# A change to a kernel

A Trainium2 kernel in Tile. Each change is traced through the code before it is run; then its result is given, and at the end why.

## The inputs

From the reference program:

~~~python
D_MODEL = 1024
BATCH = 1
SEQ = 256
DEPTH = 2
N_MEM = 256
HEAD_DIM = 64
N_MEM_HEADS = 4
MEM_WIDTH = N_MEM_HEADS * HEAD_DIM
CONV_WIDTH = D_MODEL - MEM_WIDTH
CONV_K = 3
N_Q_HEADS = CONV_WIDTH // HEAD_DIM
N_KV_HEADS = 4
GROUP = N_Q_HEADS // N_KV_HEADS
Q_WIDTH = N_Q_HEADS * HEAD_DIM
KV_WIDTH = N_KV_HEADS * HEAD_DIM
A_PROJ = 3 * CONV_WIDTH + MEM_WIDTH
B_PROJ = Q_WIDTH + MEM_WIDTH
WINDOW = 128
BLOCK = 128
REL_BUCKETS = 32
REL_MAX_DIST = 128
D_FF = ((8 * D_MODEL + 3 * 256 - 1) // (3 * 256)) * 256
N_A = DEPTH // 2
N_B = DEPTH - N_A
EPS = 1e-5
N_MIXERS = 2
N_ML_LAYERS = (DEPTH + 1) // 2
N_NSA_LAYERS = DEPTH // 2
RMS_EPS = 1e-6
LN_EPS = 1e-6
NEG_INF = -1e30
ML_INNER = 2 * D_MODEL
ML_HEADS = 4
ML_DH = ML_INNER // ML_HEADS
ML_CONV = 4
ML_QKV_BLK = 4
ML_NBLK = ML_INNER // ML_QKV_BLK
ML_CHUNK = 64
NSA_HEADS = 16
NSA_GROUPS = 4
NSA_HPG = NSA_HEADS // NSA_GROUPS
NSA_DK = 64
NSA_DV = 64
NSA_INNER = NSA_HEADS * NSA_DV
ROPE_DIM = NSA_DK // 4
def setup_inputs(seed=0):
    out = dict(first_inputs(seed))
    for name, value in second_inputs(seed + 1).items():
        if name != "x":
            out[name + "_2"] = value
    return out
def setup_inputs(seed=0):
    import zlib
    import numpy as np
    out = dict(_drawn_inputs(seed))
    spreads = {}
    factors = {'kv_norm': 3.934,
     'b_sinks': 6.75,
     'mem_norm': 7.967,
     'ml_conv_b_2': 3.077,
     'ml_ln_w_2': 5.395,
     'ml_skip_2': 8.0,
     'nsa_norm_2': 8.0,
     'nsa_b_gate_2': 8.0,
     'nsa_cmp_pe_2': 4.659,
     'final_norm_2': 2.957}
    for name, (base, spread) in spreads.items():
        noise = np.random.default_rng([zlib.crc32(name.encode()), seed]).standard_normal(out[name].shape)
        drawn = base * np.exp(spread * noise) if base else spread * noise
        out[name] = __import__('jax').numpy.asarray(drawn.astype(out[name].dtype))
    for name, factor in factors.items():
        out[name] = (out[name] * factor).astype(out[name].dtype)
    return out
~~~

## The kernel

This version passes the check below. Parts that the changes do not touch are left out, as marked.

~~~python
from contextlib import ExitStack
import numpy as np
import concourse.bass as bass
import concourse.tile as tile
from concourse import mybir
from concourse.masks import make_identity
from concourse._compat import with_exitstack
F32 = mybir.dt.float32
F32R = mybir.dt.float32r
AF = mybir.ActivationFunctionType
OP = mybir.AluOpType
AX = mybir.AxisListType
P = 128
S = 256
D = 1024
# ... lines 16 to 24 stand in the diff
    return out
def _phase_b(name, layer, nk, rows=None):
    rows = np.arange(nk * P) if rows is None else rows
    out = []
    for h in range(2):
        for i in range(nk // 2):
# ... lines 31 to 36 stand in the diff
    c = _blocks("a_w_in", 0, np.arange(1536, 2304))
    q = _blocks("a_w_in", 0, np.arange(2304, 2560))
# ... lines 39 to 54 left out
def _swa_blocks():
    k = _blocks("w_kv", None, np.arange(256))
    q = _blocks("b_w_q", 0, np.arange(768))
    m = _blocks("b_w_q", 0, np.arange(768, 1024))
# ... lines 59 to 67 stand in the diff
    return (3584 + 3 * h + b).reshape(-1)
def _nsa_blocks():
    def f(a, n):
        return _blocks("nsa_w_in_2", 0, np.arange(a, a + n))
    q, kc, vc = f(0, 1024), f(1024, 256), f(1280, 256)
    ks, kw, z = f(1536, 256), f(2048, 256), f(2560, 1024)
    gate = [("nsa_w_in_2", 0, _nsa_gate_cols())]
    first = kc + vc + ks + kw + gate
# ... lines 76 to 81 left out
def stream():
# ... lines 83 to 89 left out
    first, kk, rest = _swa_blocks()
    out += _phase_a(first[0])
    out += [("blk", b, 0) for b in kk[0]]
# ... lines 93 to 108 stand in the diff
    ws = np.zeros((len(specs), P, 1024), np.float32)
    def mat(name, layer):
        a = inputs[name]
        return a if layer is None else a[layer]
    for t, (kind, what, i) in enumerate(specs):
        if kind == "grp":
            v = ws[t].reshape(P, 2, 4, P)
            for b, (name, layer, cols) in enumerate(what):
                w = mat(name, layer)[256 * i:256 * i + 256][:, cols]
                v[:, :, b, :len(cols)] = w.reshape(2, P, len(cols)).transpose(1, 0, 2)
        elif kind == "blk":
            name, layer, cols = what
# ... lines 121 to 126 stand in the diff
            w = mat(name, layer)[rows][:, cols]
            v[:, :, :len(cols)] = w.reshape(2, P, len(cols)).transpose(1, 0, 2)
        else:
            v = ws[t].reshape(P, 2, 2, 256)
            w = inputs[what][:, 256 * i:256 * i + 256, 256:512]
            v[...] = w.reshape(2, 2, P, 256).transpose(2, 1, 0, 3)
    return ws
_SM = {}
# ... lines 135 to 141 stand in the diff
NSM = _n
def lay_small(inputs):
    sm = np.zeros((P, NSM), np.float32)
    def put(name, a):
        o, w = _SM[name]
        a = a.reshape(a.shape[0], -1)
        sm[:a.shape[0], o:o + w] = a
    def feat(v):
        return v.reshape(-1, P).T
    put("mem_norm", feat(inputs["mem_norm"]))
    for l in range(2):
        put("mix%d" % l, feat(inputs["norm_mix"][l]))
        put("ffn%d" % l, feat(inputs["norm_ffn"][l]))
    put("kvn", feat(inputs["kv_norm"]))
    put("fin", feat(inputs["final_norm"]))
# ... lines 157 to 167 stand in the diff
    wif = inputs["ml_w_if_2"][0].reshape(3, 4, P, 4, 8)
    put("wif", wif.transpose(2, 0, 1, 3, 4))
    put("sinks", np.broadcast_to(inputs["b_sinks"][0], (P, 12)))
# ... lines 171 to 201 left out
def kernel_body(ctx, tc, ws, xn, xT0, memn, memT0, small, band, rope, gfin, gfin2,
# ... lines 203 to 207 left out
    def dbg(name, ap):
        if dump is not None and name in dump:
            nc.sync.dma_start(dump[name], ap)
# ... lines 211 to 219 stand in the diff
    def acc(name="acc"):
        return bank("acc", name, 4)
    def trb(name="trb"):
        return bank("tr", name, 2)
    def att(name="att"):
        return bank("att", name, 2)
    def chunk(name, dt=F32):
        return cp.tile([P, 260], dt, tag="c", name=name)[:, :S]
    def col(name, w=1):
        return sm.tile([P, w], F32, tag="s%d" % w, name=name)
    def load_w():
        t = cur[0]
        cur[0] += 1
        raw = wp.tile([P, 1024], F32, tag="raw", name="raw")
        nc.sync.dma_start(raw, ws[t])
        hi = wp.tile([P, 1024], F32R, tag="hi", name="hi")
        lo = wp.tile([P, 1024], F32R, tag="lo", name="lo")
        nc.scalar.activation(hi, raw, AF.Copy)
        nc.vector.tensor_tensor(lo, raw, hi, op=OP.subtract)
        return specs[t][0], hi, lo
    smt = const.tile([P, NSM], F32, name="smt")
    def sv(name, i=0, n=1, rows=P):
        o = _SM[name][0]
        return smt[:rows, o + i:o + i + n]
# ... lines 244 to 247 left out
    ident = const.tile([P, P], F32, name="ident")
    make_identity(nc, ident)
    def split(src, name, gain=None):
        hi = chunk(name + "h", F32R)
        lo = chunk(name + "l", F32R)
# ... lines 253 to 260 left out
        hi = big.tile([P, 8, S], F32R, tag="xth", name="xth", bufs=2)
        lo = big.tile([P, 8, S], F32R, tag="xtl", name="xtl", bufs=2)
# ... lines 263 to 270 left out
    def transpose_x(src, tt, half, todo):
        pt = trb("xtp")
        for c in range(4):
            kc = 4 * half + c
            nc.tensor.transpose(pt[:, c * P:(c + 1) * P], src[:, kc * P:(kc + 1) * P], ident)
        for pair, gain in todo:
            for c in range(4):
                kc = 4 * half + c
                split_into(pair[0][:, kc, tt * P:(tt + 1) * P], pair[1][:, kc, tt * P:(tt + 1) * P],
                           pt[:, c * P:(c + 1) * P], gain[:, kc:kc + 1])
    def sumsq(src, half, ss, scale=1.0):
# ... lines 282 to 284 left out
    def rsq(ss, eps):
        v = col("var")
        nc.vector.tensor_tensor(v, ss[:, 0:1], ss[:, 1:2], op=OP.add)
        nc.vector.tensor_scalar(v, v, 1.0 / D, eps, op0=OP.mult, op1=OP.add)
        s = col("std")
# ... lines 290 to 295 stand in the diff
        for tt in range(2):
            nc.tensor.transpose(pt[:, tt * P:(tt + 1) * P], cols2[tt].to_broadcast([P, P]), ident)
        rb = wk.tile([P, S], F32, tag="rb", name="rb", bufs=2)
        nc.scalar.activation(rb, pt[:, :S], AF.Copy)
        rb8 = None
        if scale8:
            rb8 = wk.tile([P, S], F32, tag="rb8", name="rb8", bufs=2)
            nc.scalar.activation(rb8, pt[:, :S], AF.Copy, scale=0.125)
        return rb, rb8
    def mm3(o, lh, ll, rh, rl, start, stop):
# ... lines 306 to 311 stand in the diff
            kind, hi, lo = load_w()
            assert kind == "grp"
            for k2 in range(2):
                kc = 2 * i + k2
# ... lines 316 to 322 left out
    def proj_blk(pair, kinds, evac):
        for kd in kinds:
            kind, hi, lo = load_w()
            assert kind == "blk"
            a = acc()
            for kc in range(8):
# ... lines 329 to 334 stand in the diff
        for i in range(ntile):
            tiles.append(load_w())
        def one(i, tt):
            _, hi, lo = tiles[i]
            for k2 in range(2):
                kc = 2 * i + k2
                lh, ll = lhs(kc)
                o = k2 * 512
                s = slice(tt * P, tt * P + P)
                nc.tensor.matmul(accs[tt][:, :n], lh[:, s], hi[:, o:o + n], start=kc == 0, stop=False)
                nc.tensor.matmul(accs[tt][:, :n], lh[:, s], lo[:, o:o + n], start=False, stop=False)
                nc.tensor.matmul(accs[tt][:, :n], ll[:, s], hi[:, o:o + n], start=False,
                                 stop=kc == 2 * ntile - 1)
# ... lines 348 to 353 stand in the diff
            evac(tt, accs[tt][:, :n])
    x = [big.tile([P, D], F32, tag="x%d" % tt, name="x%d" % tt) for tt in range(2)]
    def residual(lhs, ntile, after):
        for h in range(2):
            def ev(tt, p, h=h):
                xs = x[tt][:, 512 * h:512 * h + 512]
# ... lines 360 to 365 stand in the diff
            self.pair = xt_pair()
            self.todo = [(self.pair, gain)]
            if gain2 is not None:
# ... lines 369 to 391 left out
    for kc in range(8):
# ... lines 393 to 395 left out
    for tt in range(2):
# ... lines 397 to 401 left out
    mrb, _ = bcast_row(mr)
# ... lines 403 to 406 left out
        for hh in range(2):
# ... lines 408 to 412 left out
    accs = [acc() for _ in range(4)]
    for i in range(4):
        _, hi, lo = load_w()
# ... lines 416 to 429 left out
    for tt in range(2):
# ... lines 431 to 434 left out
    for kc in range(8):
        split_into(nm0.pair[0][:, kc], nm0.pair[1][:, kc], xti[:, kc], sv("mix0", kc))
    for tt in range(2):
# ... lines 438 to 441 left out
    def softmax_tail(pr, sums, extra=None):
        rs = col("rs", 2)
# ... lines 444 to 455 stand in the diff
            for hh in range(2):
# ... lines 457 to 471 stand in the diff
            lg = pl.rearrange("p (h k) -> p h k", h=2)
            nc.vector.tensor_reduce(mx, lg, axis=AX.X, op=OP.max, negate=True)
            for hh in range(2):
# ... lines 475 to 481 stand in the diff
                v = MV[kb, l][:, (2 * b + hh) * 64:(2 * b + hh) * 64 + 64]
                nc.tensor.matmul(po[64 * hh:64 * hh + 64, :S], v, pts[kb][:, hh], start=kb == 0, stop=kb == 1)
        yT[6 + b] = split(po[:, :S], "ym")
    yT = [None] * 8
    tmp = {}
    def ev_a(kd, p):
        k, i = kd
# ... lines 489 to 495 stand in the diff
            nc.gpsimd.tensor_tensor(c, c, nm0.rb, op=OP.mult)
            tmp["c"] = c
        elif k == "u":
# ... lines 499 to 501 left out
            w = [sv("aconv", tap * 6 + i) for tap in range(3)]
            nc.scalar.activation(cv, v, AF.Copy, scale=w[2])
            nc.vector.scalar_tensor_tensor(cv[:, 1:], v[:, :S - 1], w[1], cv[:, 1:], op0=OP.mult, op1=OP.add)
# ... lines 505 to 517 stand in the diff
            k, i = kd
            t = chunk("ff")
            nc.vector.tensor_tensor(t, p, nm.rb, op=OP.mult)
# ... lines 521 to 529 left out
    nm = Norm(sv("ffn0", 0, 8), 1e-5)
# ... lines 531 to 540 left out
    y1 = [None] * 8
    def ev_b(kd, p):
# ... lines 543 to 550 left out
                nc.vector.tensor_tensor(KO[g][64:128], p[s], nm1.rb[s], op=OP.mult)
            return
# ... lines 553 to 579 stand in the diff
            for hh in range(2):
                h = 2 * i + hh
                nc.vector.tensor_tensor_reduce(pr[hh], lg[:, hh], bandt[h][:, S - n:], -1.0,
                                               nsink[:, h:h + 1], OP.add, OP.min, mx[:, hh:hh + 1])
                nc.scalar.activation(pr[hh], pr[hh], AF.Exp, scale=-1.0, bias=mx[:, hh:hh + 1],
                                     accum_out=sums[:, hh:hh + 1])
            es = col("es", 2)
            nc.vector.tensor_tensor(es, mx, sv("sinks", 2 * i, 2), op=OP.add)
# ... lines 588 to 601 stand in the diff
        b = chunk("band")
        nc.sync.dma_start(b, band[:, h])
        bandt.append(b)
    gft = big.tile([P, D], F32, tag="gf", name="gft", bufs=1)
    nc.sync.dma_start(gft, gfin.to_broadcast([P, D]))
    first, kk, rest = _swa_blocks()
    proj_a(nm1.pair, first[1], ev_b)
    proj_blk(nm1.pair2, kk[1], ev_b)
    def ev_v(tt, p):
# ... lines 611 to 620 stand in the diff
    nml = Norm(gml, 1e-5, final=True)
    ffn(1, nm, nml)
# ... lines 623 to 649 stand in the diff
    nc.gpsimd.memset(ones4, 1.0)
    mskT = const.tile([P, S], F32, name="mskT")
    nc.gpsimd.memset(mskT, 0.0)
    nc.gpsimd.affine_select(out=mskT[:, 0:P], in_=mskT[:, 0:P], compare_op=OP.is_ge, fill=NEG, base=0,
                            pattern=[[1, P]], channel_multiplier=-1)
    mskN = const.tile([P, S], F32, name="mskN")
    nc.gpsimd.memset(mskN, 0.0)
    nc.gpsimd.affine_select(out=mskN[:, P:S], in_=mskN[:, P:S], compare_op=OP.is_ge, fill=NEG, base=0,
                            pattern=[[-1, P]], channel_multiplier=1)
    xin = [None] * 16
    xc = [None] * 16
# ... lines 661 to 695 stand in the diff
            a = chunk("xin")
            nc.vector.tensor_tensor(a, p, nml.rb, op=OP.mult)
            cv = chunk("xc")
            w = [sv("mconv", tap * 16 + c) for tap in range(4)]
            nc.scalar.activation(cv, a, AF.Copy, scale=w[3])
            for d in range(1, 4):
                nc.vector.scalar_tensor_tensor(cv[:, d:], a[:, :S - d], w[3 - d], cv[:, d:],
                                               op0=OP.mult, op1=OP.add)
# ... lines 704 to 723 stand in the diff
        rt = chunk("rt")
        nc.gpsimd.memset(rt, 0.0)
        row = [chunk("row")[0:4] for i in range(5)]
        ip, xf, e, lf, bc = row
        nc.vector.tensor_scalar(ip, pr[0:4, 0:S], sv("bi", rows=4), None, op0=OP.add)
        nc.vector.tensor_scalar(xf, pr[0:4, S:2 * S], sv("bf", rows=4), None, op0=OP.add)
        nc.vector.scalar_tensor_tensor(e, xf, -1.0, xf, op0=OP.mult, op1=OP.max)
        nc.scalar.activation(e, e, AF.Exp, scale=-1.0)
        nc.vector.tensor_scalar(e, e, 1.0, None, op0=OP.add)
        nc.scalar.activation(lf, e, AF.Ln)
        nc.vector.scalar_tensor_tensor(lf, xf, 0.0, lf, op0=OP.min, op1=OP.subtract)
        nc.vector.tensor_tensor_scan(bc, ones4, lf, 0.0, OP.mult, OP.add)
        nc.vector.tensor_tensor(rt[0:4], ip, bc, op=OP.subtract)
        nc.vector.tensor_tensor_scan(e, rt[0:4], rt[0:4], 0.0, OP.max, OP.max)
# ... lines 738 to 749 stand in the diff
                                RC[:, tt, 32 + t:33 + t].to_broadcast([P, P]), ident)
        w0 = chunk("w0")
        w1 = chunk("w1")
        nc.vector.tensor_tensor(w0, pm[:, 0:S], mskT, op=OP.add)
# ... lines 754 to 759 stand in the diff
        for c in range(4):
            nc.tensor.matmul(pq[:, S:S + P], kt[4 * t + c][:, P:S], xc[4 * t + c][:, P:S],
                             start=c == 0, stop=c == 3)
# ... lines 763 to 768 stand in the diff
            for h, n in enumerate((257, 256)):
                nc.tensor.matmul(pn[h][:, :n], w0[:, tt * P:(tt + 1) * P], vnat[0, t, h][:, :n],
# ... lines 771 to 778 left out
            rd = col("rd")
# ... lines 780 to 785 left out
            nc.vector.tensor_scalar(v, v, 1e-6, None, op0=OP.add)
            nc.scalar.activation(v, v, AF.Sqrt)
            nc.vector.reciprocal(v, v)
# ... lines 789 to 805 stand in the diff
                nc.scalar.activation(y, pt[:, ii * S:(ii + 1) * S], AF.Copy, scale=sv("mlw", c))
# ... lines 807 to 815 stand in the diff
        w1t.append([])
# ... lines 817 to 826 left out
    nc.gpsimd.affine_select(out=cmask, in_=cmask, compare_op=OP.is_ge, fill=NEG, base=-31,
                            pattern=[[P, 2], [-16, 16]], channel_multiplier=1)
    valid = const.tile([P, 1], F32, name="valid")
    nc.gpsimd.memset(valid, 1.0)
    nc.gpsimd.affine_select(out=valid, in_=valid, compare_op=OP.is_ge, fill=0.0, base=-31,
                            pattern=[[1, 1]], channel_multiplier=1)
# ... lines 833 to 838 left out
    for br in ("ks", "kw"):
# ... lines 840 to 856 left out
    yn = [None] * 8
    ptc = [None] * 4
    def rope_to(q, outs):
# ... lines 860 to 864 left out
        for o, s in outs:
            nc.vector.tensor_tensor(o, a[s], sh[s], op=OP.add)
# ... lines 867 to 891 stand in the diff
        nc.scalar.activation(KCM[0:64, :, 0], kv4, AF.Copy)
        nc.scalar.activation(KCM[64:128, :, 1], kv4, AF.Copy)
        pv = att("vcmp")
# ... lines 895 to 899 left out
        for g in range(4):
# ... lines 901 to 907 stand in the diff
                o = tt * 64 + pp * 32
                nc.tensor.matmul(pl[:, o:o + 32], qn[2 * g + pp][:, tt * P:(tt + 1) * P],
                                 KCM[:, g].rearrange("p h c -> p (h c)"), start=True, stop=True)
        sc = wk.tile([P, 2, 4, 16], F32, tag="csc", name="csc", bufs=2)
        nc.vector.tensor_tensor(sc, pl[:, 0:P].rearrange("p (t h c) -> p t h c", t=2, h=4),
                                cmask.unsqueeze(2).to_broadcast([P, 2, 4, 16]), op=OP.add)
        mx = sm.tile([P, 2, 4], F32, tag="cmx", name="cmx")
        nc.vector.tensor_reduce(mx, sc, axis=AX.X, op=OP.max)
        nc.vector.tensor_tensor(sc, sc, mx.unsqueeze(3).to_broadcast([P, 2, 4, 16]), op=OP.subtract)
        nc.scalar.activation(sc, sc, AF.Exp)
        su = sm.tile([P, 2, 4], F32, tag="csu", name="csu")
        nc.vector.tensor_reduce(su, sc, axis=AX.X, op=OP.add)
        nc.vector.reciprocal(su, su)
        nc.vector.tensor_tensor(su, su, gate[:, :, 4 * g:4 * g + 4], op=OP.mult)
# ... lines 922 to 927 stand in the diff
        ptc[g] = chunk("ptc")
# ... lines 929 to 941 stand in the diff
                for hh in range(2):
                    nc.vector.tensor_tensor_reduce(pr[hh], lg[:, hh], mskN[:, S - n:], -1.0, -NEG,
                                                   OP.add, OP.min, mx[:, hh:hh + 1])
                    nc.scalar.activation(pr[hh], pr[hh], AF.Exp, scale=-1.0, bias=mx[:, hh:hh + 1],
                                         accum_out=sums[:, hh:hh + 1])
                rs = col("rs", 2)
                nc.vector.reciprocal(rs, sums)
                h0 = 16 * (1 + b) + 2 * i
# ... lines 950 to 963 stand in the diff
        yn[i] = split(y, "yn")
    def ev_n(kd, p):
        k, i = kd
        rb = nmn.rb
        if k in ("kc", "vc"):
            for g in (2 * i, 2 * i + 1):
                s = slice(64 * (g % 2), 64 * (g % 2) + 64)
# ... lines 971 to 977 stand in the diff
            outs = []
# ... lines 979 to 982 left out
        elif k == "g":
# ... lines 984 to 986 left out
            pt = trb("gtp")
# ... lines 988 to 997 left out
        else:
            szn[i] = chunk("szn")
# ... lines 1000 to 1008 stand in the diff
        for b in range(2):
# ... lines 1010 to 1016 left out
    def last(tt, h):
        sumsq(x[tt], h, fss[tt])
        if h == 1:
            r = rsq(fss[tt], 1e-6)
            for hh in range(2):
                xs = x[tt][:, 512 * hh:512 * hh + 512]
# ... lines 1023 to 1029 stand in the diff
    def tr(a):
        return np.ascontiguousarray(a[0].T.reshape(8, P, S).transpose(1, 0, 2))
# ... lines 1032 to 1046 left out
def kernel(**inputs):
# ... lines 1048 to 1052 left out
    for name, a in lay_inputs(inputs).items():
        arrays["in_%s_dram" % name] = a
        args.append(nc.dram_tensor("in_%s_dram" % name, a.shape, mybir.dt.from_np(a.dtype),
# ... lines 1056 to 1061 left out
~~~

## The check

Each version is built for the chip and then run in the instruction-level simulator with its race detector on. The run must end, and the outputs must be finite and agree with the reference within bounds. A version can fail by a data race, a semaphore race, a deadlock, NaN or inf, wrong values, a read of memory that it has not written, or a refusal by the build. The simulator fills memory that was never written with NaN and refuses most reads of bytes that still belong to an earlier tile. Tile gives a tile its slot at its first write; tiles of one tag take their slots in the order in which the code first writes them, while other ready work may be reordered; a deadlock over slots is found when the kernel is built.

## Change 1, to the kernel above

~~~diff
--- before.py
+++ after.py
@@ -16,9 +16,6 @@
 NEG = -1.0e30
 def _blocks(name, layer, cols):
     return [(name, layer, np.asarray(cols[i:i + P])) for i in range(0, len(cols), P)]
-def _ml_perm():
-    t, j, n = np.meshgrid(np.arange(4), np.arange(4), np.arange(128), indexing="ij")
-    return (512 * t + 4 * n + j).reshape(-1)
 def _phase_a(blocks):
     out = [("grp", blocks[:4], i) for i in range(4)]
     out += [("blk", b, 0) for b in blocks[4:]]
@@ -31,6 +28,9 @@
             out.append(("row", (name, layer, rows[i * 256:(i + 1) * 256],
                                 np.arange(512 * h, 512 * h + 512)), i))
     return out
+OUT_ORDER = [6, 7, 0, 1, 2, 3, 4, 5]
+def _phase_k(name, order):
+    return [("rowk", (name, 0, k), 0) for k in order]
 def _a_in_blocks():
     u = _blocks("a_w_in", 0, np.arange(0, 768))
     b = _blocks("a_w_in", 0, np.arange(768, 1536))
@@ -59,9 +59,8 @@
     first = m + q[0:2], [("m", 0), ("m", 1), ("q", 0), ("q", 1)]
     return first, (k, [("k", 0), ("k", 1)]), (q[2:], [("q", i) for i in range(2, 6)])
 def _ml_blocks():
-    pm = _ml_perm()
-    x = _blocks("ml_w_in_2", 0, pm)
-    z = _blocks("ml_w_in_2", 0, 2048 + pm)
+    x = _blocks("ml_w_in_2", 0, np.arange(2048))
+    z = _blocks("ml_w_in_2", 0, np.arange(2048, 4096))
     return x + z, [("x", i) for i in range(16)] + [("z", i) for i in range(16)]
 def _nsa_gate_cols():
     h, b = np.meshgrid(np.arange(16), np.arange(3), indexing="xy")
@@ -93,16 +92,16 @@
     out += [("row", ("w_kv", None, np.arange(i * 256, i * 256 + 256), np.arange(256, 512)), i)
             for i in range(4)]
     out += [("blk", b, 0) for b in rest[0]]
-    out += _phase_b("b_w_out", 0, 8)
+    out += _phase_k("b_w_out", OUT_ORDER)
     out += _phase_a(_ffn_blocks(1)[0]) + _phase_b("w_down", 1, 22)
     out += _phase_a(_ml_blocks()[0])
-    out += _phase_b("ml_w_out_2", 0, 16, _ml_perm())
+    out += _phase_k("ml_w_out_2", range(16))
     first, rest = _nsa_blocks()
     out += _phase_a(first[0])
     vcols = np.concatenate([np.arange(1792, 2048), np.arange(2304, 2560)])
     out += [("row", ("nsa_w_in_2", 0, np.arange(i * 256, i * 256 + 256), vcols), i) for i in range(4)]
     out += [("blk", b, 0) for b in rest[0]]
-    out += _phase_b("nsa_w_out_2", 0, 8)
+    out += _phase_k("nsa_w_out_2", range(8))
     return out
 def lay_stream(inputs):
     specs = stream()
@@ -121,6 +120,9 @@
             v = ws[t].reshape(P, 8, P)
             w = mat(name, layer)[:, cols]
             v[:, :, :len(cols)] = w.reshape(8, P, len(cols)).transpose(1, 0, 2)
+        elif kind == "rowk":
+            name, layer, k = what
+            ws[t] = mat(name, layer)[k * P:(k + 1) * P]
         elif kind == "row":
             name, layer, rows, cols = what
             v = ws[t].reshape(P, 2, 512)
@@ -135,7 +137,7 @@
 _n = 0
 for _name, _w in (("mem_norm", 8), ("mix0", 8), ("mix1", 8), ("ffn0", 8), ("ffn1", 8), ("kvn", 8),
                   ("fin", 8), ("mln", 8), ("nsan", 8), ("aconv", 18), ("mconv", 64), ("mcb", 16),
-                  ("mlw", 16), ("mskip", 16), ("wq", 64), ("wk", 64), ("wv", 64), ("wif", 384),
+                  ("mlw", 16), ("mskip", 16), ("wq", 64), ("wk", 64), ("wv", 64), ("wvt", 64), ("wif", 384),
                   ("sinks", 12), ("bgate", 1), ("bi", 1), ("bf", 1), ("pe", 32)):
     _SM[_name] = (_n, _w)
     _n += _w
@@ -157,11 +159,12 @@
     put("mln", feat(inputs["ml_norm_2"][0]))
     put("nsan", feat(inputs["nsa_norm_2"][0]))
     put("aconv", inputs["a_conv_w"][0].reshape(3, 6, P).transpose(2, 0, 1))
-    pm = _ml_perm()
-    put("mconv", inputs["ml_conv_w_2"][0][:, pm].reshape(4, 16, P).transpose(2, 0, 1))
-    put("mcb", feat(inputs["ml_conv_b_2"][0][pm]))
-    put("mlw", feat(inputs["ml_ln_w_2"][0][pm]))
-    put("mskip", feat(inputs["ml_skip_2"][0][pm]))
+    put("mconv", inputs["ml_conv_w_2"][0].reshape(4, 16, P).transpose(2, 0, 1))
+    put("mcb", feat(inputs["ml_conv_b_2"][0]))
+    put("mlw", feat(inputs["ml_ln_w_2"][0]))
+    put("mskip", feat(inputs["ml_skip_2"][0]))
+    wv = inputs["ml_w_v_2"][0].transpose(0, 2, 1).reshape(16, P, 4)
+    put("wvt", wv.transpose(1, 0, 2))
     for name in ("q", "k", "v"):
         w = inputs["ml_w_%s_2" % name][0].reshape(4, P, 4, 4)
         put("w" + name, w.transpose(1, 0, 2, 3))
@@ -211,9 +214,10 @@
     const = ctx.enter_context(tc.tile_pool(name="const", bufs=1))
     wp = ctx.enter_context(tc.tile_pool(name="wp", bufs=4))
     big = ctx.enter_context(tc.tile_pool(name="big", bufs=1))
-    cp = ctx.enter_context(tc.tile_pool(name="cp", bufs=66))
+    cp = ctx.enter_context(tc.tile_pool(name="cp", bufs=64))
     wk = ctx.enter_context(tc.tile_pool(name="wk", bufs=2))
     sm = ctx.enter_context(tc.tile_pool(name="sm", bufs=8))
+    dr = ctx.enter_context(tc.tile_pool(name="dr", bufs=1, space=bass.MemoryType.DRAM))
     ps = ctx.enter_context(tc.tile_pool(name="ps", bufs=1, space=bass.MemoryType.PSUM))
     def bank(tag, name, bufs):
         return ps.tile([P, 512], F32, tag=tag, name=name, bufs=bufs)
@@ -290,6 +294,9 @@
         nc.scalar.activation(s, v, AF.Sqrt)
         r = col("rst")
         nc.vector.reciprocal(r, s)
+        nc.vector.tensor_scalar(v, v, r, r, op0=OP.mult, op1=OP.mult)
+        nc.vector.tensor_scalar(v, v, -0.5, 1.5, op0=OP.mult, op1=OP.add)
+        nc.vector.tensor_tensor(r, r, v, op=OP.mult)
         return r
     def bcast_row(cols2, scale8=False):
         pt = trb("rbp")
@@ -306,6 +313,16 @@
         nc.tensor.matmul(o, lh, rh, start=start, stop=False)
         nc.tensor.matmul(o, lh, rl, start=False, stop=False)
         nc.tensor.matmul(o, ll, rh, start=False, stop=stop)
+    jobs = []
+    def tick(width=3):
+        for g in list(jobs[:width]):
+            try:
+                next(g)
+            except StopIteration:
+                jobs.remove(g)
+    def drain_to(done, width=3):
+        while not done():
+            tick(width)
     def proj_a(pair, kinds, evac):
         accs = [acc() for _ in range(4)]
         for i in range(4):
@@ -329,6 +346,7 @@
                 mm3(a[:, :S], hi[:, kc * P:kc * P + P], lo[:, kc * P:kc * P + P],
                     pair[0][:, kc], pair[1][:, kc], kc == 0, kc == 7)
             evac(kd, a[:, :S])
+            tick()
     def proj_nat(lhs, n, ntile, evac, tail):
         accs = [acc() for _ in range(2)]
         tiles = []
@@ -348,6 +366,7 @@
         for i in range(ntile - tail):
             for tt in range(2):
                 one(i, tt)
+            tick()
         for tt in range(2):
             for i in range(ntile - tail, ntile):
                 one(i, tt)
@@ -360,6 +379,35 @@
                 nc.vector.tensor_tensor(xs, p, xs, op=OP.add)
                 after(tt, h)
             proj_nat(lhs, 512, ntile, ev, min(2, ntile))
+    def residual_k(lhs, order, after, tail=2, width=3):
+        accs = [[acc() for _ in range(2)] for _ in range(2)]
+        late = []
+        n = len(order)
+        for m, kc in enumerate(order):
+            drain_to(lambda: lhs[kc] is not None, width)
+            kind, hi, lo = load_w()
+            assert kind == "rowk"
+            def one(tt, h, m=m, kc=kc, hi=hi, lo=lo):
+                s = slice(tt * P, tt * P + P)
+                c = slice(512 * h, 512 * h + 512)
+                o = accs[tt][h]
+                nc.tensor.matmul(o, lhs[kc][0][:, s], hi[:, c], start=m == 0, stop=False)
+                nc.tensor.matmul(o, lhs[kc][0][:, s], lo[:, c], start=False, stop=False)
+                nc.tensor.matmul(o, lhs[kc][1][:, s], hi[:, c], start=False, stop=m == n - 1)
+            if m < n - tail:
+                for tt in range(2):
+                    for h in range(2):
+                        one(tt, h)
+                tick(width)
+            else:
+                late.append(one)
+        for h in range(2):
+            for tt in range(2):
+                for one in late:
+                    one(tt, h)
+                xs = x[tt][:, 512 * h:512 * h + 512]
+                nc.vector.tensor_tensor(xs, accs[tt][h], xs, op=OP.add)
+                after(tt, h)
     class Norm:
         def __init__(self, gain, eps, scale8=False, gain2=None, final=False):
             self.eps, self.scale8, self.final = eps, scale8, final
@@ -444,12 +492,6 @@
         nc.vector.reciprocal(rs, sums)
         for hh in range(2):
             nc.vector.tensor_scalar(pr[hh], pr[hh], rs[:, hh:hh + 1], None, op0=OP.mult)
-    def probs(tt, n, name):
-        pl = att(name)
-        mx = col("mx", 2)
-        sums = col("sums", 2)
-        pr = [chunk("pr")[:, :n] for _ in range(2)]
-        return pl, mx, sums, pr
     def spread(pr, tt, nkb, pts):
         pt = trb("ptp")
         for kb in range(nkb):
@@ -457,15 +499,22 @@
                 o = (kb * 2 + hh) * P
                 nc.tensor.transpose(pt[:, o:o + P], pr[hh][:, kb * P:(kb + 1) * P], ident)
         for kb in range(nkb):
-            nc.scalar.activation(pts[kb][:, :, tt * P:(tt + 1) * P],
-                                 pt[:, kb * 256:kb * 256 + 256].rearrange("p (h q) -> p h q", h=2),
-                                 AF.Copy)
-    def pt_tiles():
-        return [wk.tile([P, 2, S], F32, tag="mpt%d" % kb, name="pts", bufs=2) for kb in range(2)]
+            src = pt[:, kb * 256:kb * 256 + 256].rearrange("p (h q) -> p h q", h=2)
+            dst = pts[kb]
+            if dst.shape[2] == S:
+                dst = dst[:, :, tt * P:(tt + 1) * P]
+            nc.scalar.activation(dst, src, AF.Copy)
+    def wide():
+        return wk.tile([P, 2, S], F32, tag="mpt", name="pts", bufs=6)
+    def narrow():
+        return chunk("ptn").rearrange("p (h q) -> p h q", h=2)
     def mem_attention(qT, l, b, yT):
-        pts = pt_tiles()
-        for tt in range(2):
-            pl, mx, sums, pr = probs(tt, S, "mlg")
+        prs = []
+        for tt in range(2):
+            pl = att("mlg")
+            mx, sums = col("mx", 2), col("sums", 2)
+            pr = [chunk("pr") for _ in range(2)]
+            prs.append(pr)
             for hh in range(2):
                 nc.tensor.matmul(pl[:, hh * S:(hh + 1) * S], qT[:, tt * P:(tt + 1) * P], MK[l][b][hh],
                                  start=True, stop=True)
@@ -475,7 +524,11 @@
                 nc.scalar.activation(pr[hh], lg[:, hh], AF.Exp, bias=mx[:, hh:hh + 1],
                                      accum_out=sums[:, hh:hh + 1])
             softmax_tail(pr, sums)
-            spread(pr, tt, 2, pts)
+            yield
+        pts = [wide(), wide()]
+        for tt in range(2):
+            spread(prs[tt], tt, 2, pts)
+            yield
         po = att("mpv")
         for kb in range(2):
             for hh in range(2):
@@ -489,7 +542,7 @@
         if k == "q":
             q = chunk("qm")
             nc.vector.tensor_tensor(q, p, nm0.rb8, op=OP.mult)
-            tmp["q", i] = q
+            jobs.append(mem_attention(q, 0, i, yT))
         elif k == "c":
             c = chunk("cc")
             nc.vector.tensor_tensor(c, p, nm0.rb, op=OP.mult)
@@ -505,13 +558,12 @@
             nc.vector.scalar_tensor_tensor(cv[:, 2:], v[:, :S - 2], w[0], cv[:, 2:], op0=OP.mult, op1=OP.add)
             nc.gpsimd.tensor_tensor(cv, cv, nm0.rb, op=OP.mult)
             tmp["cv"] = cv
-            if i in (2, 3):
-                mem_attention(tmp["q", i - 2], 0, i - 2, yT)
         else:
             y = chunk("yy")
             nc.vector.tensor_tensor(y, p, tmp["cv"], op=OP.mult)
             yT[i] = split(y, "yt")
     proj_a(nm0.pair, _a_in_blocks()[1], ev_a)
+    drain_to(lambda: not jobs)
     def ffn(l, nm, after):
         gT = []
         def ev(kd, p):
@@ -553,27 +605,23 @@
         q = chunk("qq")
         nc.vector.tensor_tensor(q, p, nm1.rb8, op=OP.mult)
         if k == "m":
-            tmp["q", i] = q
+            jobs.append(mem_attention(q, 1, i, y1))
         else:
             qs[i] = q
             if i > 1:
-                if i == 2:
-                    swa(0)
-                    swa(1)
-                if i == 4:
-                    mem_attention(tmp["q", 0], 1, 0, y1)
-                if i == 5:
-                    mem_attention(tmp["q", 1], 1, 1, y1)
-                swa(i)
+                jobs.append(swa(i))
     nsink = const.tile([P, 12], F32, name="nsink")
     nc.vector.tensor_scalar(nsink, sv("sinks", 0, 12), -1.0, None, op0=OP.mult)
     def swa(i):
-        pts = pt_tiles()
         g2 = [(2 * i + hh) // 3 for hh in range(2)]
+        prs = []
         for tt in range(2):
             n = P * (1 + tt)
-            pl, mx, sums, pr = probs(tt, n, "slg")
+            pl = att("slg")
             lg = pl.rearrange("p (h k) -> p h k", h=2)[:, :, :n]
+            mx, sums = col("mx", 2), col("sums", 2)
+            pr = [chunk("pr")[:, :n] for _ in range(2)]
+            prs.append(pr)
             for hh in range(2):
                 kk = (KE, KO)[hh][g2[hh]]
                 nc.tensor.matmul(lg[:, hh], qs[i][:, tt * P:(tt + 1) * P], kk[:, :n], start=True, stop=True)
@@ -588,14 +636,18 @@
             nc.scalar.activation(es, es, AF.Exp)
             nc.vector.tensor_tensor(sums, sums, es, op=OP.add)
             softmax_tail(pr, sums)
-            spread(pr, tt, 1 + tt, pts)
+            yield
+        pts = [wide(), narrow()]
+        for tt in range(2):
+            spread(prs[tt], tt, 1 + tt, pts)
+            yield
         po = att("spv")
         for hh in range(2):
             v = VN[0][:, g2[hh] * 64:g2[hh] * 64 + 64]
             nc.tensor.matmul(po[64 * hh:64 * hh + 64, :S], v, pts[0][:, hh], start=True, stop=False)
         for hh in range(2):
             v = VN[1][:, g2[hh] * 64:g2[hh] * 64 + 64]
-            nc.tensor.matmul(po[64 * hh:64 * hh + 64, P:S], v, pts[1][:, hh, P:S], start=False, stop=True)
+            nc.tensor.matmul(po[64 * hh:64 * hh + 64, P:S], v, pts[1][:, hh], start=False, stop=True)
         y1[i] = split(po[:, :S], "ys")
     bandt = []
     for h in range(12):
@@ -611,10 +663,11 @@
         VN[tt] = chunk("vn")
         nc.scalar.activation(VN[tt], p, AF.Copy, scale=nm1.r[tt])
     proj_nat(lambda kc: (nm1.pair2[0][:, kc], nm1.pair2[1][:, kc]), S, 4, ev_v, 0)
+    jobs.append(swa(0))
+    jobs.append(swa(1))
     proj_blk(nm1.pair, rest[1], ev_b)
     nm = Norm(sv("ffn1", 0, 8), 1e-5)
-    order = [6, 7, 0, 1, 2, 3, 4, 5]
-    residual(lambda kc: y1[kc], 4, nm)
+    residual_k(y1, OUT_ORDER, nm)
     dbg("x_mix1", x[0])
     gml = const.tile([P, 8], F32, name="gml")
     nc.vector.tensor_tensor(gml, sv("fin", 0, 8), sv("mln", 0, 8), op=OP.mult)
@@ -623,27 +676,50 @@
     dbg("x_b1", x[0])
     def w4(name):
         return sv(name, 0, 64).rearrange("p (t i j) -> p t i j", t=4, i=4)
-    def bc4(a, axis):
-        return a
     wif = sv("wif", 0, 384).rearrange("p (s t i g) -> p s t i g", s=3, t=4, i=4)
     AM = const.tile([P, 4, 4, 4], F32, name="am")
     t4 = const.tile([P, 4, 4, 4], F32, name="t4")
     for i in range(4):
-        a = w4("wq")[:, :, i, :].unsqueeze(3).to_broadcast([P, 4, 4, 4])
-        b = w4("wk")[:, :, i, :].unsqueeze(2).to_broadcast([P, 4, 4, 4])
+        a = w4("wk")[:, :, i, :].unsqueeze(3).to_broadcast([P, 4, 4, 4])
+        b = w4("wq")[:, :, i, :].unsqueeze(2).to_broadcast([P, 4, 4, 4])
         nc.gpsimd.tensor_tensor(AM if i == 0 else t4, a, b, op=OP.mult)
         if i:
             nc.gpsimd.tensor_tensor(AM, AM, t4, op=OP.add)
-    WF = [const.tile([P, 4, 4, 32], F32, name="wf%d" % s) for s in range(2)]
+    RA = const.tile([P, 16, 4], F32, name="ra")
+    dA = dr.tile([4, P, 16], F32, name="da")
+    nc.sync.dma_start(dA.rearrange("t n c -> n t c"), AM.rearrange("p t a b -> p t (a b)"))
+    nc.sync.dma_start(RA, dA.rearrange("t (k m) (j c) -> (m j) (t k) c", k=4, j=4))
+    WF = []
     t8 = const.tile([P, 4, 4, 8], F32, name="t8")
     for s, names in ((0, (("wq", 0), ("wk", 1))), (1, (("wv", 2),))):
-        nc.gpsimd.memset(WF[s], 0.0)
+        f = const.tile([P, 4, 4, 8], F32, name="f%d" % s)
+        first = True
         for name, src in names:
             for i in range(4):
                 a = w4(name)[:, :, i, :].unsqueeze(3).to_broadcast([P, 4, 4, 8])
                 b = wif[:, src, :, i, :].unsqueeze(2).to_broadcast([P, 4, 4, 8])
-                nc.gpsimd.tensor_tensor(t8, a, b, op=OP.mult)
-                nc.gpsimd.tensor_tensor(WF[s][:, :, :, 0:8], WF[s][:, :, :, 0:8], t8, op=OP.add)
+                nc.gpsimd.tensor_tensor(f if first else t8, a, b, op=OP.mult)
+                if not first:
+                    nc.gpsimd.tensor_tensor(f, f, t8, op=OP.add)
+                first = False
+        d = dr.tile([4, P, 32], F32, name="df%d" % s)
+        nc.sync.dma_start(d.rearrange("t n c -> n t c"), f.rearrange("p t j g -> p t (j g)"))
+        w = const.tile([P, 16, 32], F32, name="wf%d" % s)
+        nc.gpsimd.memset(w, 0.0)
+        nc.sync.dma_start(w[:, :, 0:8], d.rearrange("t (k m) (j g) -> (m j) (t k) g", k=4, j=4))
+        WF.append(w)
+    bmask = const.tile([P, 32], F32, name="bmask")
+    nc.gpsimd.memset(bmask, 1.0)
+    nc.gpsimd.affine_select(out=bmask, in_=bmask, compare_op=OP.is_ge, fill=0.0, base=0,
+                            pattern=[[-4, 32]], channel_multiplier=1)
+    nc.gpsimd.affine_select(out=bmask, in_=bmask, compare_op=OP.is_ge, fill=0.0, base=3,
+                            pattern=[[4, 32]], channel_multiplier=-1)
+    def blockdiag(r, c):
+        b = chunk("bd")[:, :P]
+        nc.gpsimd.tensor_tensor(b.rearrange("p (m j) -> p m j", j=4),
+                                bmask.unsqueeze(2).to_broadcast([P, 32, 4]),
+                                r[:, c:c + 1, :].to_broadcast([P, 32, 4]), op=OP.mult)
+        return b
     sel = const.tile([P, 32], F32, name="sel")
     nc.vector.tensor_reduce(sel, ident.rearrange("p (c r) -> p r c", c=4), axis=AX.X, op=OP.add)
     ones4 = const.tile([4, S], F32, name="ones4")
@@ -661,35 +737,39 @@
     kt = [None] * 16
     sz = [None] * 16
     vnat = {}
-    def mix4(dst, srcs, w):
-        nc.scalar.activation(dst, srcs[0], AF.Copy, scale=w[:, 0:1])
-        for j in range(1, 4):
-            nc.vector.scalar_tensor_tensor(dst, srcs[j], w[:, j:j + 1], dst, op0=OP.mult, op1=OP.add)
+    wvt = sv("wvt", 0, 64).rearrange("p (c i) -> p c i", c=16)
     def ml_head(t):
-        vts = []
-        for i in range(4):
-            v = chunk("vT")
-            mix4(v, xin[4 * t:4 * t + 4], w4("wv")[:, t, i, :])
-            vts.append(v)
-        for tt in range(2):
-            pt = trb("vtp")
-            for i in range(4):
-                nc.tensor.transpose(pt[:, i * P:(i + 1) * P], vts[i][:, tt * P:(tt + 1) * P], ident)
+        bds = [blockdiag(wvt, 4 * t + j) for j in range(4)]
+        bda = [blockdiag(RA, 4 * t + j) for j in range(4)]
+        for tt in range(2):
+            pv = att("pv")
+            for j in range(4):
+                nc.tensor.matmul(pv[:, j * P:(j + 1) * P], xin[4 * t + j][:, tt * P:(tt + 1) * P], bds[j],
+                                 start=True, stop=True)
             for h in range(2):
                 v = cp.tile([P, 260], F32, tag="c", name="vnat")
-                nc.scalar.activation(v[:, 0:256], pt[:, 256 * h:256 * h + 256], AF.Copy)
+                nc.scalar.activation(v[:, 0:256], pv[:, 256 * h:256 * h + 256], AF.Copy)
                 if h == 0:
                     nc.gpsimd.memset(v[:, 256:257], 1.0)
                 vnat[tt, t, h] = v
-        for j in range(4):
-            k = chunk("kt")
-            mix4(k, xc[4 * t:4 * t + 4], AM[:, t, j, :])
-            kt[4 * t + j] = k
+            yield
+        for jp in range(2):
+            pk = att("pk")
+            for j in (2 * jp, 2 * jp + 1):
+                c = 4 * t + j
+                o = (j % 2) * S
+                nc.tensor.matmul(pk[:, o:o + S], bda[j], xc[c], start=True, stop=True)
+                kt[c] = chunk("kt")
+                nc.scalar.activation(kt[c], pk[:, o:o + S], AF.Copy)
+            yield
         for s, src in ((0, xc), (1, xin)):
             for g in range(4):
-                nc.tensor.matmul(pg[32 * g:32 * g + 32, :S], WF[s][:, t, g, :], src[4 * t + g],
+                nc.tensor.matmul(pg[32 * g:32 * g + 32, :S], WF[s][:, 4 * t + g, :], src[4 * t + g],
                                  start=t == 0 and s == 0, stop=t == 3 and s == 1, tile_position=(0, 32 * g))
-    pg = att("gates")
+        if t == 3:
+            yield
+            yield from ml_gates()
+    pg = trb("gates")
     def ev_ml(kd, p):
         k, c = kd
         if k == "x":
@@ -704,20 +784,19 @@
             nc.scalar.activation(cv, cv, AF.Silu, bias=sv("mcb", c))
             xin[c], xc[c] = a, cv
             if c % 4 == 3:
-                ml_head(c // 4)
+                jobs.append(ml_head(c // 4))
         else:
             zt = chunk("zt")
             nc.vector.tensor_tensor(zt, p, nml.rb, op=OP.mult)
             nc.scalar.activation(zt, zt, AF.Silu)
             sz[c] = zt
-            if c == 0:
-                ml_gates()
             if c % 4 == 3:
-                ml_score(c // 4)
+                jobs.append(ml_score(c // 4))
     RC = const.tile([P, 2, P], F32, name="rc")
     def ml_gates():
         gs = chunk("gs")
         nc.vector.tensor_copy(gs, pg[:, :S])
+        yield
         pr = att("gsum")
         nc.tensor.matmul(pr[0:4, 0:S], sel[:, 0:4], gs, start=True, stop=True)
         nc.tensor.matmul(pr[0:4, S:2 * S], sel[:, 4:8], gs, start=True, stop=True)
@@ -738,12 +817,17 @@
         nc.vector.tensor_scalar(rt[32:36], e, -1.0, None, op0=OP.mult)
         nc.vector.tensor_tensor(xf, bc, e, op=OP.add)
         nc.scalar.activation(rt[64:68], xf, AF.Exp, scale=-1.0)
+        yield
+        yield
         pt = trb("rtp")
         for tt in range(2):
             nc.tensor.transpose(pt[:, tt * P:(tt + 1) * P], rt[:, tt * P:(tt + 1) * P], ident)
         nc.scalar.activation(RC, pt[:, :S].rearrange("p (t c) -> p t c", t=2), AF.Copy)
+        tmp["gates"] = True
     yml = [None] * 16
     def ml_score(t):
+        while "gates" not in tmp:
+            yield
         pm = trb("mb")
         for tt in range(2):
             nc.tensor.transpose(pm[:, tt * P:(tt + 1) * P],
@@ -754,6 +838,7 @@
         nc.vector.tensor_tensor(w1[:, :P], pm[:, P:S], mskT[:, 0:P], op=OP.add)
         nc.scalar.activation(w0, w0, AF.Exp, bias=RC[:, 0, t:t + 1])
         nc.scalar.activation(w1[:, :P], w1[:, :P], AF.Exp, bias=RC[:, 1, t:t + 1])
+        yield
         pq = att("qk")
         for c in range(4):
             nc.tensor.matmul(pq[:, 0:S], kt[4 * t + c][:, 0:P], xc[4 * t + c], start=c == 0, stop=c == 3)
@@ -763,6 +848,7 @@
         sc = 512.0 ** -0.5
         nc.vector.scalar_tensor_tensor(w0, pq[:, 0:S], sc, w0, op0=OP.mult, op1=OP.mult)
         nc.vector.scalar_tensor_tensor(w1[:, :P], pq[:, S:S + P], sc, w1[:, :P], op0=OP.mult, op1=OP.mult)
+        yield
         hn = [None, None]
         for tt in range(2):
             pn = [att("num%d" % h) for h in range(2)]
@@ -789,17 +875,16 @@
             nc.vector.tensor_tensor(rd, rd, v, op=OP.mult)
             nb = col("nb")
             nc.vector.tensor_scalar(nb, mv[:, 0:1], rd, -1.0, op0=OP.mult, op1=OP.mult)
-            hn[tt] = wk.tile([P, 512], F32, tag="hn", name="hn", bufs=2)
+            hn[tt] = [chunk("hn") for _ in range(2)]
             for h in range(2):
-                nc.scalar.activation(hn[tt][:, h * 256:h * 256 + 256], pn[h][:, :256], AF.Identity,
-                                     scale=rd, bias=nb)
+                nc.scalar.activation(hn[tt][h], pn[h][:, :256], AF.Identity, scale=rd, bias=nb)
+            yield
         for hp in range(2):
             pt = trb("htp")
             for ii in range(2):
                 for tt in range(2):
                     o = ii * S + tt * P
-                    i = 2 * hp + ii
-                    nc.tensor.transpose(pt[:, o:o + P], hn[tt][:, i * P:(i + 1) * P], ident)
+                    nc.tensor.transpose(pt[:, o:o + P], hn[tt][hp][:, ii * P:(ii + 1) * P], ident)
             for ii in range(2):
                 c = 4 * t + 2 * hp + ii
                 y = chunk("yml")
@@ -807,9 +892,10 @@
                 nc.vector.scalar_tensor_tensor(y, xc[c], sv("mskip", c), y, op0=OP.mult, op1=OP.add)
                 nc.gpsimd.tensor_tensor(y, y, sz[c], op=OP.mult)
                 yml[c] = split(y, "yl")
+            yield
     proj_a(nml.pair, _ml_blocks()[1], ev_ml)
     nmn = Norm(sv("nsan", 0, 8), 1e-6, scale8=True)
-    residual(lambda kc: yml[kc], 8, nmn)
+    residual_k(yml, range(16), nmn)
     dbg("x_ml", x[0])
     w1t = []
     for kv in range(2):
@@ -867,25 +953,29 @@
     def compress():
         hid = {}
         for kv, name in enumerate(("kc", "vc")):
-            X = [chunk("X") for _ in range(4)]
             ph = att("hid")
             for m4 in range(4):
-                Xv = X[m4].rearrange("p (m g c) -> p m g c", m=4, g=4)
+                X = chunk("X")
+                Xv = X.rearrange("p (m g c) -> p m g c", m=4, g=4)
                 nc.gpsimd.memset(Xv[:, :, :, 15:16], 0.0)
                 for mm in range(4):
                     m = 4 * m4 + mm
                     src = KC[name][:, :, 2 * m:2 * m + 225:16]
                     nc.vector.tensor_scalar(Xv[:, mm, :, 0:15], src, sv("pe", kv * 16 + m), None, op0=OP.add)
-                    nc.tensor.matmul(ph[0:64, 0:P], X[m4][:, mm * 64:mm * 64 + 64],
+                    nc.tensor.matmul(ph[0:64, 0:P], X[:, mm * 64:mm * 64 + 64],
                                      w1t[kv][m // 2][:, (m % 2) * P:(m % 2) * P + P],
                                      start=m == 0, stop=m == 15)
             h = wk.tile([64, P], F32, tag="hid", name="hid", bufs=2)
             nc.scalar.activation(h, ph[0:64, 0:P], AF.Silu)
+            hid[name] = h
+            yield
+        for name in ("kc", "vc"):
             pt = trb("hidT")
-            nc.tensor.transpose(pt[:, 0:64], h, ident[0:64, 0:64])
+            nc.tensor.transpose(pt[:, 0:64], hid[name], ident[0:64, 0:64])
             ht = wk.tile([P, 64], F32, tag="hidT", name="hidT", bufs=2)
             nc.scalar.activation(ht, pt[:, 0:64], AF.Copy)
             hid[name] = ht
+        yield
         pk = att("kcmp")
         nc.tensor.matmul(pk[0:64, 0:64], w2t[:, 0], hid["kc"], start=True, stop=True)
         kv4 = pk[0:64, 0:64].rearrange("p (g c) -> p g c", g=4)
@@ -901,7 +991,10 @@
             for hh in range(4):
                 nc.scalar.activation(VCM[g][32 * hh:32 * hh + 16, hh * 64:hh * 64 + 64],
                                      pv[32 * hh:32 * hh + 16, g * 64:g * 64 + 64], AF.Copy)
+        tmp["cmp"] = True
     def cmp_group(g):
+        while "cmp" not in tmp:
+            yield
         pl = att("clg")
         for tt in range(2):
             for pp in range(2):
@@ -922,6 +1015,8 @@
         pc = pcm[g % 2]
         nc.vector.tensor_tensor(pc[:, :, :, 0:16], sc, su.unsqueeze(3).to_broadcast([P, 2, 4, 16]),
                                 op=OP.mult)
+        yield
+        yield
         pt = trb("ctp")
         for tt in range(2):
             nc.tensor.transpose(pt[:, tt * P:(tt + 1) * P], pc[:, tt].rearrange("p h c -> p (h c)"), ident)
@@ -929,13 +1024,15 @@
         nc.scalar.activation(ptc[g], pt[:, :S], AF.Copy)
     def nsa_pair(i):
         g = i // 2
-        pts = {}
-        for b, br in enumerate(("ks", "kw")):
-            pts[b] = pt_tiles()
-            for tt in range(2):
-                n = P * (1 + tt)
-                pl, mx, sums, pr = probs(tt, n, "nlg")
+        prs = {}
+        for tt in range(2):
+            n = P * (1 + tt)
+            for b, br in enumerate(("ks", "kw")):
+                pl = att("nlg")
                 lg = pl.rearrange("p (h k) -> p h k", h=2)[:, :, :n]
+                mx, sums = col("mx", 2), col("sums", 2)
+                pr = [chunk("pr")[:, :n] for _ in range(2)]
+                prs[b, tt] = pr
                 for hh in range(2):
                     nc.tensor.matmul(lg[:, hh], qr[i][:, tt * P:(tt + 1) * P], KEO[br, g][hh][:, :n],
                                      start=True, stop=True)
@@ -950,14 +1047,21 @@
                 nc.vector.tensor_tensor(rs, rs, gate[:, tt, h0:h0 + 2], op=OP.mult)
                 for hh in range(2):
                     nc.vector.tensor_scalar(pr[hh], pr[hh], rs[:, hh:hh + 1], None, op0=OP.mult)
-                spread(pr, tt, 1 + tt, pts[b])
+            yield
+        pts = [[wide(), narrow()] for _ in range(2)]
+        for tt in range(2):
+            for b in range(2):
+                spread(prs[b, tt], tt, 1 + tt, pts[b])
+            yield
+        while ptc[g] is None:
+            yield
         po = att("npv")
         nc.tensor.matmul(po[:, :S], VCM[g][:, (i % 2) * P:(i % 2) * P + P], ptc[g], start=True, stop=False)
         for b in range(2):
             for kb in range(2):
                 for hh in range(2):
                     v = VS[kb, b][:, g * 64:g * 64 + 64]
-                    nc.tensor.matmul(po[64 * hh:64 * hh + 64, kb * P:S], v, pts[b][kb][:, hh, kb * P:S],
+                    nc.tensor.matmul(po[64 * hh:64 * hh + 64, kb * P:S], v, pts[b][kb][:, hh],
                                      start=False, stop=(b == 1 and kb == 1))
         y = chunk("yn")
         nc.vector.tensor_tensor(y, po[:, :S], szn[i], op=OP.mult)
@@ -971,7 +1075,7 @@
                 nc.vector.tensor_tensor(KC[k][0:64, g], p[s], rb[s], op=OP.mult)
                 nc.vector.tensor_tensor(KC[k][64:128, g, 0:S - 1], p[s, 1:S], rb[s, 1:S], op=OP.mult)
             if k == "vc" and i == 1:
-                compress()
+                jobs.append(compress())
         elif k in ("ks", "kw"):
             a = chunk("kra")
             nc.vector.tensor_tensor(a, p, rb, op=OP.mult)
@@ -1000,9 +1104,9 @@
             nc.vector.tensor_tensor(szn[i], p, rb, op=OP.mult)
             nc.scalar.activation(szn[i], szn[i], AF.Silu)
             if i % 2:
-                cmp_group(i // 2)
-                nsa_pair(i - 1)
-                nsa_pair(i)
+                jobs.append(cmp_group(i // 2))
+                jobs.append(nsa_pair(i - 1))
+                jobs.append(nsa_pair(i))
     first, rest = _nsa_blocks()
     proj_a(nmn.pair, first[1], ev_n)
     def ev_vs(tt, p):
@@ -1023,7 +1127,7 @@
                 nc.vector.scalar_tensor_tensor(xs, xs, r, gf2[:, 512 * hh:512 * hh + 512],
                                                op0=OP.mult, op1=OP.mult)
             nc.sync.dma_start(out[tt * P:(tt + 1) * P], x[tt])
-    residual(lambda kc: yn[kc], 4, last)
+    residual_k(yn, range(8), last)
     assert cur[0] == len(specs)
 def lay_inputs(inputs):
     inputs = {k: np.asarray(v) for k, v in inputs.items()}
~~~

### Trace

1. Hunks in order.
   - `_ml_perm` goes; `_phase_k`, `OUT_ORDER` and kind "rowk" arrive. `_ml_blocks`, `mconv`, `mcb`, `mlw`, `mskip` take natural feature order; `wvt` (64 columns) is added.
   - `cp` goes from 66 to 64 slots; DRAM pool `dr` is added.
   - `rsq` gains a Newton step on `v`, `r`.
   - `jobs`, `tick`, `drain_to` and `residual_k` (4 acc banks) are added.
   - Attention, `swa`, `ml_head`, `ml_gates`, `ml_score`, `compress`, `cmp_group` and `nsa_pair` become generators. Tag `mpt` has 6 slots; `narrow()` is a chunk; `hn` becomes chunks.
   - ML setup adds `RA`, `dA`, `f0`/`f1`, `df0`/`df1`, `bmask`, `blockdiag`. `pg` moves from tag `att` to `tr`.

2. Stream order. `residual_k(y1, OUT_ORDER, nm)` loads 8 tiles, and `_phase_k("b_w_out", OUT_ORDER)` lays 8 in that order, each holding rows k*128 to k*128+127. ML has 16 against 16, NSA 8 against 8. No job calls `load_w`, so interleaving cannot shift `cur`. `late` keeps two weight pairs of 4 slots. The default arguments of `one` bind `hi` and `lo` per trip.

3. Newton step. `v` already holds mean plus eps; `v*r*r`, then `-0.5*v+1.5`, then `r*v` is the right refinement. The two pointer scalars are both fp32 and so share one dtype, as the Trainium skill's Vector engine page requires.

4. V projection. Old: v_i = sum_j wv[n,i,j] x_j. `transpose(0, 2, 1).reshape(16, P, 4)` puts input feature 4n+j on the row and i last. `bmask` keeps p-4m >= 0 and 3+4m-p >= 0, so p//4 == m. `bds[j]` is then block diagonal, input by output. `xin.T @ bds` gives [token, feature]; four blocks of 128 fill one bank. Each start clears the bank's bits, but each of these groups is a single matmul, so no partial sum is lost.

5. Was swapping wq and wk an error? AM[a,b] = sum_i wk[i,a] wq[i,b]. `bda.T @ xc` yields kt_b = sum_a AM[a,b] xc_a = wq^T wk x. The old code gave AM[j,l] = wq^T wk applied to x_l, the same value. The swap matches the new operand side.

6. DRAM rearrangement. dA is [4,128,16]. In `(m j)`, m has stride 16 and j stride 4 with count 4, so they merge to stride 4, count 128. In `(t k)`, t has stride 2048 and k stride 512 with count 4, which also merges. For `df`: m 32, j 8, t 4096, k 1024, all mergeable. Row 4m+j, chunk 4t+k agrees with natural order. `dA` and `df` are tiles, so the write and the following read carry a tracked dependency; same-queue order alone would not suffice. The memset of `w` and the DMA into `w[:, :, 0:8]` overlap in one tracked tile.

7. Could `w` and `f`, made in a loop in a `bufs=1` pool, share a slot? They have names `wf0`, `wf1` and `f0`, `f1`. The old comprehension kept both WF tiles live under the same names and passed, and had no variable to take a tag from. `ident`-style tiles give no contrary sign. Names separate them.

8. Gate accumulation. `pg` starts at t=0, s=0 once per 32-partition quadrant. Jobs run first in, first out, so head 0's gate segment precedes head 1's, and the stop falls at t=3, s=1. `pg` holds one of two `tr` banks until `gs` is copied. Between those points only `att` is used, since `ml_score` spins on `"gates" not in tmp`. `mb` and `rtp` come later. All four quadrants are written before `pg[:, :S]` is read.

9. Chunk slots in ML, in code order. After x0..x3 head 0 is queued; x4 and x5 do V, x6 and x7 do kt, x8 the gates. At x15: 8 xin, 16 xc, 12 kt, 12 vnat = 48. Head 2's gate step frees 4; head 3 adds 8 `bd` and 2 vnat = 54. At z5: xc, kt, vnat 48, sz 6, `rt` plus five rows 6 = 60. At z7 the gates finish and scores 0 and 1 take w0 and w1: 48+8+4 = 60. At z8 a ninth sz makes 61, then the qk segments free 8 kt, leaving 53. At z9: sz 54, hn +4 = 58. At z10: sz 59, each score frees 4 vnat and 2 w before adding 2 hn. Peak is about 61 of 64. Lines 771-778 are left out, but their point has room.

10. Chunks elsewhere. In `swa` at q5: three jobs hold at most 12 pr and 3 `ptn`, plus three waiting q, 4 y halves and 6 remaining bands; even with K, V and memory tiles (about 16) this is at most in the forties. NSA: two pairs hold 16 pr, then 4 `ptn`; with 16 KEO, 4 VS, queries and `szn`, roughly 55. The definitions are partly left out, so this is an estimate.

11. `mpt`. mem and `nsa_pair` each take two wide tiles, and at most three jobs run: 6 of 6. The final po matmuls release them without another `mpt` write, so no cycle. No `att` bank spans a yield; `pn` takes two at once, after `pq` has been read.

12. `narrow()` is [P,2,128]. `spread` writes kb=1 only at tt=1, as nkb = 1+tt, and the matmul into `kb*P:S` reads 128 columns. Wide kb=0 is filled by tt=0 and tt=1. mem uses two wide tiles with nkb=2. Everything read is written.

13. Can `drain_to` spin for ever? `compress` precedes `cmp_group`, which precedes its pairs; head 3 with the gates leads the scores. The head of the list always progresses. Swa 0 and 1 are queued before `residual_k`; mem jobs finish in the V projection ticks. A leftover `ml_score` only ends with StopIteration.

14. `pcm[g % 2]`: group g+2 enters the three-wide window only after group g has gone. `hid` keeps two tiles in two slots until the transposes.

15. Space. Added: wvt 256, RA 256, f 1024, bmask 128, mpt 4096 = 5760 bytes. Removed: two chunks 2112 (1040 bytes each, padded to 1056), hn 4096 = 6208. Net -448 bytes.

16. Weighing. No fault is found. The riskiest new access is the DRAM round trip feeding `RA` and `WF`, closed by `dr.tile` tracking and the mergeable strides; next is the 61-of-64 chunk peak. The forecast is that it passes.

Verdict before the run: it passes the check (chance of passing: 80 in 100).

### Result

The version passed the check.

## Why change 1 passed

A near version deadlocked:

~~~text
DeadlockException: Deadlock detected!
Tile num0_8381 (needed by I-8383, InstMatmult from kernel.py::856) is waiting for a slot of tag 'att' of pool 'ps' (bufs=2); all of that tag's slots are held by num0_8355, num1_8356.
Tile mb_8483 (needed by I-8484, InstMatmult from kernel.py::833) is waiting for a slot of tag 'tr' of pool 'ps' (bufs=2); all of that tag's slots are held by htp_8441, htp_8462.
Tile hn_8378 (needed by I-8379, InstActivation from kernel.py::880) is waiting for a slot of tag 'hn' (without tag= or offset=, a tile's tag is its name) of pool 'wk' (bufs=2); all of that tag's slots are held by hn_8294, hn_8318.
[cut]
~~~

From that version to this one (the hunks that bear on the fault; 6 others are left out):

~~~diff
--- before.py
+++ after.py
@@ -215,5 +215,5 @@
     wp = ctx.enter_context(tc.tile_pool(name="wp", bufs=4))
     big = ctx.enter_context(tc.tile_pool(name="big", bufs=1))
-    cp = ctx.enter_context(tc.tile_pool(name="cp", bufs=61))
+    cp = ctx.enter_context(tc.tile_pool(name="cp", bufs=64))
     wk = ctx.enter_context(tc.tile_pool(name="wk", bufs=2))
     sm = ctx.enter_context(tc.tile_pool(name="sm", bufs=8))
@@ -876,8 +876,7 @@
             nb = col("nb")
             nc.vector.tensor_scalar(nb, mv[:, 0:1], rd, -1.0, op0=OP.mult, op1=OP.mult)
-            hn[tt] = wk.tile([P, 512], F32, tag="hn", name="hn", bufs=2)
+            hn[tt] = [chunk("hn") for _ in range(2)]
             for h in range(2):
-                nc.scalar.activation(hn[tt][:, h * 256:h * 256 + 256], pn[h][:, :256], AF.Identity,
-                                     scale=rd, bias=nb)
+                nc.scalar.activation(hn[tt][h], pn[h][:, :256], AF.Identity, scale=rd, bias=nb)
             yield
         for hp in range(2):
@@ -886,6 +885,5 @@
                 for tt in range(2):
                     o = ii * S + tt * P
-                    i = 2 * hp + ii
-                    nc.tensor.transpose(pt[:, o:o + P], hn[tt][:, i * P:(i + 1) * P], ident)
+                    nc.tensor.transpose(pt[:, o:o + P], hn[tt][hp][:, ii * P:(ii + 1) * P], ident)
             for ii in range(2):
                 c = 4 * t + 2 * hp + ii
~~~

The easiest place to break is the storage of the normalised tokens in `ml_score`. Each generator fills `hn[0]`, yields, fills `hn[1]`, yields, and only then transposes both. At the tick where `ml_gates` finishes, score 0 leaves its wait, score 1 starts, and both advance in lockstep. First writes therefore run: score 0 `hn[0]`, score 1 `hn[0]`, score 0 `hn[1]`.

The near version kept `hn` in `wk` with `bufs=2`. Two generators need four such tiles before either transposes. Its message shows `hn_8378` waiting while `hn_8294` and `hn_8318` hold both slots. Likely these are the two first-half tiles, and `num0_8355`, `num1_8356` feed the blocked activation; that keeps both `att` slots, so `num0_8381` waits too. The message is cut.

`hn[tt] = [chunk("hn") for _ in range(2)]` puts the halves in the chunk ring. Lockstep then needs eight chunks, four at each of two ticks. At z9 live chunks reach 58, at z10 the worst count is below 64, and the recounted peak is 61 at z8. The deciding rule comes from the message and the slot rule: if tiles held across yields by concurrent generators fill their tag, and none of them can be released before another tile of that tag is written, the build deadlocks. Whether 61 slots would also suffice with the new `hn` was not run.

On a chip. No chip run of this version is shown, and a pass in the simulator leaves that open.

The trace in hindsight. The forecast was right. Step 9 decided it: its lockstep schedule and slot counts recount correctly, including four `hn` chunks at z9 and the peak of 61. Step 15's 5760, 6208 and -448 bytes also recount. Step 16 ranked the DRAM round trip first and did not name the two-slot `hn` ring as the danger that the chunks remove, so the main risk was counted but not singled out. Step 10 rested on left-out definitions and an estimate; step 7 argued tile naming partly by analogy. The pass settles, for the simulator, the `mpt` and `att` slot doubts, the `wf` naming and the rearranged strides.

To carry over. When straight-line code becomes generators stepped in turn, multiply each tile held across a yield by the generators that can be live together, in first-write order, and compare that with the `bufs` of its tag.
